# A change to a kernel

A Trainium2 kernel in raw Bass. Each change is traced through the code before it is run; then its result is given, and at the end why.

## The inputs

From the reference program:

~~~python
D_MODEL = 1024
BATCH = 1
SEQ = 256
DEPTH = 2
CHUNK = 64
GDN_HEADS = 4
GDN_DK = 128
GDN_DV = 128
CONV_K = 4
GDN_QK = GDN_HEADS * GDN_DK
GDN_V = GDN_HEADS * GDN_DV
CONV_CH = 2 * GDN_QK + GDN_V
SWA_Q_HEADS = 8
SWA_KV_HEADS = 2
SWA_HEAD_DIM = 64
SWA_Q = SWA_Q_HEADS * SWA_HEAD_DIM
SWA_KV = SWA_KV_HEADS * SWA_HEAD_DIM
WINDOW = 128
WINDOW_CHUNKS = WINDOW // CHUNK
ROT_DIM = SWA_HEAD_DIM // 4
ROPE_THETA = 500000.0
D_FF = 3584
N_EXPERTS = 8
TOP_K = 2
EPS = 1e-6
IN_SPLITS = (GDN_QK, GDN_QK, GDN_V, GDN_V, GDN_HEADS, GDN_HEADS,
             SWA_Q, SWA_KV, SWA_KV, D_MODEL, D_MODEL)
IN_WIDTH = sum(IN_SPLITS)
kernel_name = "hybrid_gdn_swa_moe_block"
~~~

The reference program's inputs, by name, type and shape:

~~~text
x: float32 [1, 256, 1024]
c: float32 [1, 1024]
positions: int32 [1, 256]
ada_w: float32 [2, 1024, 6144]
ada_b: float32 [2, 6144]
norm_mix_w: float32 [2, 1024]
norm_ffn_w: float32 [2, 1024]
w_in: float32 [2, 1024, 4872]
conv_w: float32 [2, 4, 1536]
a_log: float32 [2, 4]
dt_bias: float32 [2, 4]
gdn_norm_w: float32 [2, 128]
sinks: float32 [2, 8]
w_a_out: float32 [2, 512, 1024]
w_b_out: float32 [2, 512, 1024]
w_mix_out: float32 [2, 1024, 1024]
ffn_w_gate: float32 [1, 1024, 3584]
ffn_w_up: float32 [1, 1024, 3584]
ffn_w_down: float32 [1, 3584, 1024]
router_w: float32 [1, 1024, 8]
router_b: float32 [1, 8]
moe_w_gate: float32 [1, 8, 1024, 3584]
moe_w_up: float32 [1, 8, 1024, 3584]
moe_w_down: float32 [1, 8, 3584, 1024]
final_norm_w: float32 [1024]
~~~

## The kernel

This version passes the check below. Parts that the changes do not touch are left out, as marked.

~~~python
import math
from contextlib import ExitStack
import numpy as np
import concourse.bass as bass
from concourse import mybir
F32 = mybir.dt.float32
F32R = mybir.dt.float32r
BF16 = mybir.dt.bfloat16
I32 = mybir.dt.int32
ALU = mybir.AluOpType
ACT = mybir.ActivationFunctionType
AX = mybir.AxisListType
P = 128
EPS = 1e-6
NEG = -1e30
CHUNK = 64
ROPE_THETA = 500000.0
def build_program(nc, x, c, positions, ada_w, ada_b, norm_mix_w, norm_ffn_w, w_in, conv_w, a_log,
# ... lines 19 to 21 left out
    T = x.shape[1]
    L = ada_w.shape[0]
    KO = D // P
    TB = T // P
    NCH = T // CHUNK
    H = a_log.shape[1]
    DK = P
    NQH = sinks.shape[1]
    DH = CHUNK
    G = 2
    J = NQH // G
# ... lines 33 to 40 left out
    CTAPS = conv_w.shape[1]
# ... lines 42 to 69 left out
        for cc in range(2):
            units.append((("wb", l, cc), True))
        for cc in range(2):
# ... lines 73 to 118 left out
    def unit_dram(key):
        kind, l = key[0], key[1]
        if kind == "ada":
            q, kh = key[2:]
            return k_rows(ada_w[l, kh * 512:(kh + 1) * 512, q * 512:(q + 1) * 512]), 4
        if kind == "qkvz":
            return k_rows(w_in[l, :, key[2] * 256:(key[2] + 1) * 256]), 8
        if kind == "swq":
            return k_rows(w_in[l, key[2] * 512:(key[2] + 1) * 512, C_SWA:C_SWA + 512]), 4
        if kind == "swkv":
            return k_rows(w_in[l, :, C_SWA + 512:C_SWA + 768]), 8
        if kind == "gate":
            return k_rows(w_in[l, :, C_GATE + key[2] * 256:C_GATE + (key[2] + 1) * 256]), 8
        if kind == "wa":
            return k_rows(w_a_out[l, :, key[2] * 512:(key[2] + 1) * 512]), 4
        if kind == "mix":
            cc, kh = key[2:]
            return k_rows(w_mix_out[l, kh * 512:(kh + 1) * 512, cc * 512:(cc + 1) * 512]), 4
# ... lines 137 to 142 left out
    with ctx:
# ... lines 144 to 147 left out
        ps = [ctx.enter_context(nc.psum_tensor(f"bank{b}", [P, 512], F32)) for b in range(8)]
# ... lines 149 to 152 left out
        hT_hi = sb("hT_hi", [P, KO, T], F32R)
        hT_lo = sb("hT_lo", [P, KO, T], F32R)
        ident = sb("ident", [P, P])
# ... lines 156 to 180 left out
        egl = sb("egl", [P, H, NCH])
# ... lines 182 to 187 left out
        ob_hi = sb("ob_hi", [P, J, T], F32R, gm)
        ob_lo = sb("ob_lo", [P, J, T], F32R, gm)
        work = sb("work", [P, 17152], F32, gm)
        gm.close()
        def wk(at, *shape):
            n = int(np.prod(shape))
            v = work[:, at:at + n]
            if len(shape) == 2:
                return v.rearrange("p (a b) -> p a b", a=shape[0])
            if len(shape) == 3:
                return v.rearrange("p (a b c) -> p a b c", a=shape[0], b=shape[1])
            return v
# ... lines 200 to 225 left out
        LT = wk(14080, TB * H, P)
        AT = wk(15104, TB * H, P)
        U = wk(16128, TB * H, P)
        X = wk(8192, TB * H, P)
# ... lines 230 to 236 stand in the diff
        o_sq = wk(11008, H, T)
        o_r = wk(9216, H, T)
        y_sum = wk(0, KO, T)
        y_tmp = wk(11008, 4, T)
# ... lines 241 to 284 left out
        split_used = sem("split_used")
# ... lines 286 to 309 left out
        h_s = sem("h_ready")
# ... lines 311 to 332 left out
        lat_s = sem("la_ready")
# ... lines 334 to 345 left out
        vn_s = sem("vnew_ready")
        su_ps = sem("state_update_in_psum")
        st_s = sem("state_ready")
# ... lines 349 to 360 left out
        att_d = sem("attention_dve_read")
# ... lines 362 to 364 left out
        gate_s = sem("gates_ready")
# ... lines 366 to 411 left out
        for u, (key, _) in enumerate(units):
            level[u % RING] += 16 * (G if key[0] == "wb" else 1)
            landed_at.append(level[u % RING])
        COL_NM, COL_NF, COL_CONV = 0, L * KO, 2 * L * KO
# ... lines 416 to 420 left out
        NATT_D = att_reader.count("d")
        def att_freed(eng, l, t):
            r = att_reader[t]
            n = att_reader[:t + 1].count(r) + l * (NATT_A if r == "a" else NATT_D)
            eng.wait_ge(att_a if r == "a" else att_d, n)
        block = ctx.enter_context(nc.Block())
        @block.sync
        def _(sp):
# ... lines 429 to 441 left out
            def load(u):
                key = units[u][0]
# ... lines 444 to 574 left out
        def _(act):
# ... lines 576 to 581 left out
            def hi(n, u_wait, ring_slot, buf, free):
                act.wait_ge(landed[ring_slot], u_wait)
                if free is not None:
                    act.wait_ge(split_used, free)
                act.copy(w_hi[buf][:], ring[:, ring_slot, :]).then_inc(hi_ready, 1)
            def ahead(key, by=1):
                upto = min(s_of[key] + by, S0 - 1)
                while done[0] <= upto:
                    s = done[0]
                    u = u_of[split_keys[s]]
                    hi(s, landed_at[u], u % RING, buf_of[s], free_at[s])
                    done[0] += 1
            def product(key, by=1):
                ahead(key, by)
                act.wait_ge(split_used, s_of[key] + 1)
            def ada_copy(n, bank):
                act.wait_ge(ada_sum, n)
                act.copy(ada_rows[0:NQ, :], ps[bank][0:NQ, :]).then_inc(ada_row, 1)
# ... lines 600 to 608 left out
            def h_high(m, tmp):
                for kp in range(4):
                    act.wait_ge(hmod, 4 * m + kp + 1)
                    act.copy(hT_hi[:, 2 * kp:2 * kp + 2, :], tmp[:, 2 * kp:2 * kp + 2, :]).then_inc(h_hi_s, 1)
            act.wait_ge(cols_s, 1)
            act.activation(c_silu[:], cols[:, COL_C:COL_C + KO], ACT.Silu).then_inc(csil, 1)
            for l in range(L):
# ... lines 616 to 649 left out
                ahead(("qkvz", l, 7), 0)
# ... lines 651 to 687 left out
                def out_high(tb):
                    for g in range(G):
                        t = T_PV[tb] + g
                        att(t)
                        rows = slice(g * DH, (g + 1) * DH)
                        act.copy(ob_hi[rows, :, tb * P:(tb + 1) * P],
                                 ps[t % 4][rows, :].rearrange("p (j q) -> p j q", j=J)).then_inc(obh_s, 1)
                def exp_map(n, dst, banks):
                    for tb in range(TB):
                        act.wait_ge(maps, 4 * l + n)
                        act.activation(dst[tb], ps[banks + tb][:].rearrange("p (h c) -> p h c", h=H),
                                       ACT.Exp).then_inc(exps_s, 1)
                exp_map(2, [EG[:, :, tb * P:(tb + 1) * P] for tb in range(TB)], 6)
                turned_p(0)
# ... lines 702 to 714 stand in the diff
                    dst = (v_tok, k_tok)[n // 2][:, n % 2]
                    act.copy(dst.rearrange("p h d -> p (h d)"), ps[(6, 7, 4, 5)[n]][:]).then_inc(tok_s, 1)
                for n in range(NCH):
# ... lines 718 to 728 stand in the diff
                    ada_copy(2, 1)
                ahead(("wb", l, 1), 0)
                act.wait_ge(on_ps, l + 1)
                for n in range(2):
# ... lines 733 to 736 left out
                ahead(("wa", l, 0), 0)
                act.wait_ge(oaf, l + 1)
                act.copy(oa_hi[:], OT).then_inc(oa_h, 1)
                ahead(("wa", l, 1), 0)
                for cc in range(2):
                    ahead(("mix", l, cc, 0), 0)
                    act.wait_ge(y_sum_s, 2 * l + cc + 1)
                    act.copy(hT_hi[:, 4 * cc:4 * cc + 4, :], y_sum[:, 4 * cc:4 * cc + 4, :]).then_inc(y_hi_s, 1)
                ahead(("mix", l, 1, 1), 1)
                if l == 0:
# ... lines 747 to 754 left out
                    def f_high(i):
                        if i >= 2:
                            act.wait_ge(split_used, s_of[("fd", i - 2)] + 1)
                        act.wait_ge(fh_s, i + 1)
                        act.copy(f_hi[i % 2][:], f_h[:]).then_inc(fhh_s, 1)
                    for i in range(2 * FC):
                        f_silu(i)
                        ahead(("fu", i), 2)
# ... lines 763 to 765 left out
                    ahead(("qkvz", 1, 0), 0)
# ... lines 767 to 774 left out
            def copy_y(i):
                act.wait_ge(cb_ps, 4 * i + 1)
                act.wait_ge(split_used, S0 + MU * i)
                for n in range(2):
                    act.copy(e_y[:, n * 512:(n + 1) * 512], ps[6 + n][:]).then_inc(y_c, 1)
            with act.Fori(0, n_items) as i:
                def split(p):
                    act.wait_ge(landed[p % RING],
                                16 * (MU // RING) * i + (level[p % RING] + 16 * (p // RING + 1)))
                    act.wait_ge(split_used, MU * i + (S0 + p - NS_MOE + 1))
# ... lines 785 to 788 left out
                for p, (kind, fc, half) in enumerate(moe_units):
                    if p + 2 < MU:
                        split(p + 2)
                    if kind == "g" and half == 1:
                        act.wait_ge(split_used, MU * i + (S0 + p + 1))
# ... lines 794 to 796 left out
                    if f is not None:
                        act.wait_ge(mt_ps, FC * i + (f + 2))
                        act.wait_ge(split_used, MU * i + (S0 + (mp[("d", f - 2, 1)] + 1 if f >= 2 else 0)))
                        act.copy(h_hi[f % 2][:].rearrange("p a b -> p (a b)"), ps[4][:]).then_inc(mhh_s, 1)
                    if (kind, fc, half) == ("d", FC - 2, 1):
                        act.wait_ge(ga_s, 2 * i + 4)
                        act.wait_ge(split_used, MU * i + (S0 + mp[("u", FC - 1, 1)] + 1))
# ... lines 804 to 807 left out
        def _(pe):
            def by_token(o, xh, xl, wh, wl, start, stop):
                pe.matmul(o, xh, wh, start=start, stop=False)
                pe.matmul(o, xh, wl, start=False, stop=False)
                return pe.matmul(o, xl, wh, start=False, stop=stop)
            def by_channel(o, wh, wl, xh, xl, start, stop):
                pe.matmul(o, wh, xh, start=start, stop=False)
                pe.matmul(o, wh, xl, start=False, stop=False)
                return pe.matmul(o, wl, xh, start=False, stop=stop)
            def parts(key, k):
                pe.wait_ge(taken, u_of[key] + 1)
                b = buf_of[s_of[key]]
                return (w_hi[b][:].rearrange("p (k n) -> p k n", k=k),
                        w_lo[b][:].rearrange("p (k n) -> p k n", k=k))
            def ada_piece(l, q, bank, first, last):
                pe.wait_ge(taken, u_of[("ada", l, q, 1)] + 1)
                pe.matmul(ps[bank][0:NQ, :], pick[:, NQ - 1 - q:2 * NQ - 1 - q], ada_acc[:, (NQ * l + q) % 2, :],
                          start=first, stop=last).then_inc(ada_sum if last else ada_used, 1)
            def ada_turn(n, bank):
                pe.wait_ge(ada_row, n)
                for t in range(4):
                    ins = pe.transpose(ps[bank][:, NQ * t:NQ * (t + 1)], ada_rows[0:NQ, t * P:(t + 1) * P],
                                       ident[0:NQ, 0:NQ])
# ... lines 831 to 833 left out
            def turn_x(m, xn):
                pe.wait_ge(xn_s, 2 * m + 2)
                for kp in range(4):
                    for k in range(2):
                        for tb in range(TB):
# ... lines 839 to 854 stand in the diff
                    ins = pe.matmul(ps[banks[k]][:], ones[:],
                                    dg[:, 4 * k:4 * k + 4, :].rearrange("p a b -> p (a b)"), start=True, stop=True)
                ins.then_inc(gt_ps, 1)
            pe.wait_ge(consts, 1)
            pe.wait_ge(setup_in, SETUP_IN)
            pe.transpose(ps[0][:, 0:P], prm_a, ident[:])
            pe.transpose(ps[0][:, P:2 * P], prm_b, ident[:]).then_inc(prm_t, 1)
            for l in range(L):
                if l == 0:
                    pe.wait_ge(cols_s, 1)
                    for q in range(NQA):
                        ada_piece(0, q, 0, q == 0, q == NQA - 1)
                    ada_turn(1, 0)
                turn_x(2 * l, m_xn)
                def narrow(w, bank):
                    for ko in range(KO):
                        ins = pe.matmul(ps[bank][0:2 * H, 0:T], w[:, ko, :], m_tmp[:, ko, :],
                                        start=ko == 0, stop=ko == KO - 1)
# ... lines 873 to 878 left out
                for j in range(6):
                    if j >= 2:
                        pe.wait_ge(raw_s, 6 * l + j - 1)
                    two_blocks(("qkvz", l, j), j % 2, None if j else 2 * l)
                    if j == 0:
                        narrow(w_ba[:, l], 2)
                    if j == 1:
                        pe.wait_ge(bar_s, l + 1)
                        for tb in range(TB):
                            ins = pe.transpose(ps[2][:, 8 * tb:8 * tb + 8], ba_rows[0:2 * H, tokens(tb)],
                                               ident[0:2 * H, 0:2 * H])
# ... lines 890 to 893 left out
                for kh in range(2):
                    wh, wl = parts(("swq", l, kh), 4)
                    for tb in range(TB):
                        for kk in range(4):
                            ko = 4 * kh + kk
                            ins = by_token(ps[2 + tb][:], hT_hi[:, ko, tokens(tb)], hT_lo[:, ko, tokens(tb)],
                                           wh[:, kk, :], wl[:, kk, :], ko == 0, ko == KO - 1)
                    ins.then_inc(split_used, 1)
                l2(3)
                pe.wait_ge(raw_s, 6 * (l + 1))
                wh, wl = parts(("swkv", l), KO)
                for tb in range(TB):
                    for ko in range(KO):
                        ins = by_token(ps[tb][:, 0:2 * P], hT_hi[:, ko, tokens(tb)], hT_lo[:, ko, tokens(tb)],
                                       wh[:, ko, :], wl[:, ko, :], ko == 0, ko == KO - 1)
                ins.then_inc(split_used, 1)
                pe.wait_ge(sw_s, 6 * l + 2)
                for j in (6, 7):
                    two_blocks(("qkvz", l, j), j - 4)
# ... lines 913 to 918 left out
                for t in (0, 1):
                    b = step(t)
                    for jj in range(2):
                        for tb in range(TB):
                            j = 2 * t + jj
                            ins = pe.transpose(b[:, jj * T + tb * P:jj * T + (tb + 1) * P],
                                               a_qk[:, tb, 2 * j:2 * j + 2, :].rearrange("p g d -> p (g d)"), ident[:])
# ... lines 926 to 928 left out
                for tb in range(TB):
                    ins = pe.transpose(b[:, tb * P:(tb + 1) * P],
                                       a_qk[:, tb, NQH:NQH + G, :].rearrange("p g d -> p (g d)"), ident[:])
                ins.then_inc(att_ps, 1)
                pe.wait_ge(att_a, NATT_A * l + 3)
                def scores(tb):
                    keys, per = P * (tb + 1), 4 // (tb + 1)
                    for n in range(NQH // per):
                        t = T_SCORE[tb] + n
                        b = step(t)
                        for m in range(per):
                            h = n * per + m
                            g, j = divmod(h, J)
                            rows = slice(g * DH, (g + 1) * DH)
                            ins = pe.matmul(b[:, m * keys:(m + 1) * keys], a_qT[rows, j, tokens(tb)],
                                            a_kT[rows, 0:keys], start=True, stop=True)
                        ins.then_inc(att_ps, 1)
                def turn_p(tb):
                    pe.wait_ge(pn_s, TB * l + tb + 1)
                    for n in range(2 * (tb + 1)):
                        b = step(T_TURN[tb] + n)
                        for m in range(4):
                            h, kb = divmod(4 * n + m, tb + 1)
                            ins = pe.transpose(b[:, m * P:(m + 1) * P], a_s[tb][:, h, tokens(kb)], ident[:])
# ... lines 953 to 963 left out
                def spread(lhsT, rows, banks):
                    for tb in range(TB):
                        ins = pe.matmul(ps[banks + tb][:], lhsT, rows[:, tb, :], start=True, stop=True)
# ... lines 967 to 985 left out
                ins.then_inc(lat, 1)
                pe.wait_ge(exps_s, 6 * l + 6)
                for tb in range(TB):
                    for h in range(H):
# ... lines 990 to 1001 stand in the diff
                        if lev > 1:
                            pe.wait_ge(xx_s, 10 * l + 2 * (lev - 2) + tb + 1)
                        for h in range(H):
                            n = tb * H + h
# ... lines 1006 to 1016 stand in the diff
                        for n in range(4):
                            if n == 2:
                                pe.wait_ge(u_s, 10 * (l + 1))
                            src = (vT, kT)[n // 2]
                            for h in range(H):
                                ins = pe.transpose(ps[(6, 7, 4, 5)[n]][:, h * P:(h + 1) * P],
                                                   src[:, h, tokens(n % 2)], ident[:])
                            ins.then_inc(tok_ps, 1)
                    for tb in range(TB):
                        pe.wait_ge(u_s, 10 * l + 2 * (lev - 1) + tb + 1)
                        for h in range(H):
                            n = tb * H + h
                            if lev < 5:
                                pe.matmul(ps[6 + tb][:, h * P:(h + 1) * P], XT[:, n, :], U[:, n, :],
                                          start=True, stop=True)
                            ins = pe.matmul(ps[2 + tb][:, h * P:(h + 1) * P], U[:, n, :], XT[:, n, :],
                                            start=True, stop=True)
# ... lines 1034 to 1049 stand in the diff
                        pe.wait_ge(vn_s, NCH * l + n)
                    for h in range(H):
# ... lines 1052 to 1086 stand in the diff
                for n in range(2):
                    ins = pe.matmul(ps[4 + n][:], ones[:], o_sq[:, 2 * n:2 * n + 2, :].rearrange("p a b -> p (a b)"),
                                    start=True, stop=True)
                ins.then_inc(on_ps, 1)
                pe.wait_ge(gate_s, 8 * (l + 1))
                if l == 0:
                    pe.wait_ge(ada_s, 2)
                branch("wb", 1, (0, 1), ob_hi, ob_lo)
# ... lines 1095 to 1097 left out
                branch("wa", 0, (6, 7), oa_hi, oa_lo)
                branch("wa", 1, (4, 5), oa_hi, oa_lo)
                pe.wait_ge(yb_s, 4 * l + 2)
                pe.wait_ge(gt_s, 2 * l + 1)
                for kh in range(2):
                    pe.wait_ge(y_s, 2 * l + kh + 1)
                    for cc in range(2):
                        wh, wl = parts(("mix", l, cc, kh), 4)
                        for tb in range(TB):
                            for kk in range(4):
                                ko = 4 * kh + kk
                                ins = by_token(ps[2 * cc + tb][:], hT_hi[:, ko, tokens(tb)], hT_lo[:, ko, tokens(tb)],
                                               wh[:, kk, :], wl[:, kk, :], ko == 0, ko == KO - 1)
                        ins.then_inc(split_used, 1)
                if l == 0:
                    turn_x(1, f_xn)
                    def f_down(i):
                        wh, wl = parts(("fd", i), 2)
                        pe.wait_ge(fhl_s, i + 1)
                        for tb in range(TB):
                            for hf in range(2):
                                for ft in range(2):
                                    cs = slice(hf * 512, (hf + 1) * 512)
                                    ins = by_token(ps[4 + 2 * tb + hf][:], f_hi[i % 2][:, ft, tokens(tb)],
                                                   f_lo[i % 2][:, ft, tokens(tb)], wh[:, ft, cs], wl[:, ft, cs],
                                                   i == 0 and ft == 0, i == 2 * FC - 1 and ft == 1)
                        ins.then_inc(split_used, 1)
                    for i in range(2 * FC):
                        if i:
                            pe.wait_ge(fs_s, i)
                        two_blocks(("fg", i), 0, None if i else 1)
                        if i:
                            pe.wait_ge(fh_s, i)
                        two_blocks(("fu", i), 1)
                        if i:
                            f_down(i - 1)
                        if i < NQ:
                            ada_piece(1, i, 3, i == 0, i == NQ - 1)
# ... lines 1136 to 1142 left out
            for ko in range(KO):
                if ko % 2 == 0:
                    pe.wait_ge(hmod, 4 * 3 + ko // 2 + 1)
                ins = pe.matmul(ps[2][0:E, 0:T], w_router[:, ko, :], e_tmp[:, ko, :], start=ko == 0, stop=ko == KO - 1)
            ins.then_inc(logit_ps, 1)
            pe.wait_ge(lgr_s, 1)
            for tb in range(TB):
                ins = pe.transpose(ps[2][:, E * tb:E * (tb + 1)], e_y[0:E, tokens(tb)], ident[0:E, 0:E])
# ... lines 1151 to 1158 left out
            def gather(piece, done):
                pe.wait_ge(ga_s, done)
                for k in range(4):
                    for tb in range(TB):
                        ko = 4 * piece + k
                        ins = pe.matmul(ps[5][:, k * P:(k + 1) * P], e_xn[:, tb, ko * P:(ko + 1) * P],
# ... lines 1165 to 1180 left out
            with pe.Fori(0, n_items) as i:
                for p, (kind, fc, half) in enumerate(moe_units):
                    b = p % NS_MOE
                    pe.wait_ge(taken, MU * i + (U0 + p + 1))
                    if kind in "gu":
                        if p == 0:
                            pe.wait_ge(xg_s, i + 1)
                        if half == 0:
                            pe.wait_ge(ms_s if kind == "g" else mh_s, FC * i + max(fc, 1))
                        wh, wl = (w[b][:].rearrange("p (k n) -> p k n", k=4) for w in (w_hi, w_lo))
                        bank = ps[2 * (fc % 2) + (kind == "u")]
                        for kk in range(4):
                            ko = 4 * half + kk
                            ins = by_token(bank[:], xg_hi[:, ko, :], xg_lo[:, ko, :], wh[:, kk, :], wl[:, kk, :],
                                           ko == 0, ko == KO - 1)
                    else:
                        if half == 0:
# ... lines 1198 to 1200 left out
                        wh, wl = (w[b][:].rearrange("p (k n) -> p k n", k=2) for w in (w_hi, w_lo))
                        for hf in range(2):
                            for ft in range(2):
                                f = 2 * half + ft
                                cs = slice(hf * 512, (hf + 1) * 512)
                                ins = by_token(ps[6 + hf][:], h_hi[fc % 2][:, f, :], h_lo[fc % 2][:, f, :],
                                               wh[:, ft, cs], wl[:, ft, cs], fc == 0 and f == 0,
                                               fc == FC - 1 and f == 3)
                    ins.then_inc(split_used, 1)
# ... lines 1210 to 1234 left out
        def _(dve):
# ... lines 1236 to 1247 left out
            def take(u):
                key = units[u][0]
# ... lines 1250 to 1282 left out
            def ahead(key, by=1):
                take_upto(u_of[split_keys[min(s_of[key] + by, S0 - 1)]])
            def product(key, by=1):
                ahead(key, by)
                dve.wait_ge(split_used, s_of[key] + 1)
# ... lines 1288 to 1293 left out
            def modulate(m, tmp, parts=True):
# ... lines 1295 to 1298 left out
                def low(kp):
                    dve.wait_ge(h_hi_s, 4 * m + kp + 1)
                    two = slice(2 * kp, 2 * kp + 2)
                    dve.tensor_tensor(hT_lo[:, two, :], tmp[:, two, :], f32(hT_hi[:, two, :]),
                                      ALU.subtract).then_inc(h_s, 1)
                for kp in range(4):
                    dve.wait_ge(xnT, 4 * m + kp + 1)
                    for k in range(2):
                        ko = 2 * kp + k
# ... lines 1308 to 1350 left out
            def ada_columns(n, l, bank, q0, q1):
                dve.wait_ge(ada_ps, n)
                dve.tensor_tensor(adac[:, l, 4 * q0:4 * q1].rearrange("p (q t) -> p q t", t=4),
                                  ps[bank][:, 0:48].rearrange("p (t q) -> p q t", t=4)[:, q0:q1],
# ... lines 1355 to 1359 left out
            for l in range(L):
# ... lines 1361 to 1366 left out
                ahead(("qkvz", l, 0), 1)
                dve.memset(raw[0][:, :, 0:PAD], 0.0)
                link(dve.memset(raw[1][:, :, 0:PAD], 0.0))
                for j in range(6):
                    ahead(("qkvz", l, j), 1)
# ... lines 1372 to 1388 left out
                    for tap in range(CTAPS):
                        for t in range(2):
                            cc = COL_CONV + l * CTAPS * 12 + tap * 12 + 2 * j + t
                            src = raw[j % 2][:, t, tap:tap + T]
                            if tap == 0:
                                ins = dve.tensor_scalar(cv[j % 2][:, t, :], src, cols[:, cc:cc + 1], None, ALU.mult)
                            else:
                                dve.wait_ge(dve_c, at[t])
                                ins = dve.scalar_tensor_tensor(cv[j % 2][:, t, :], src, cols[:, cc:cc + 1],
# ... lines 1398 to 1402 left out
                ahead(("qkvz", l, 7), 0)
# ... lines 1404 to 1415 left out
                for rows, mask, src in ((g_rows[0], ident, 1), (g_rows[1], after_blk, 5), (g_rows[2], incl_blk, 5)):
                    for tb in range(TB):
                        ins = dve.tensor_tensor(rows[:, tb, :].rearrange("p (h c) -> p h c", h=H),
# ... lines 1419 to 1421 left out
                def evacuate(tb):
                    keys, per = P * (tb + 1), 4 // (tb + 1)
                    am, sm = (am0, am1)[tb], smax[:, tb]
                    for n in range(NQH // per):
                        t = T_SCORE[tb] + n
                        dve.wait_ge(att_ps, NTASK * l + t + 1)
                        dve.scalar_tensor_tensor(a_s[tb][:, n * per:(n + 1) * per, :],
                                                 ps[t % 4][:].rearrange("p (h k) -> p h k", h=per), float(DH) ** -0.5,
                                                 wide(am[:], [P, per, keys], 1), ALU.mult, ALU.add).then_inc(att_d, 1)
                    dve.wait_ge(att_d, NATT_D * l + (2, 6)[tb])
# ... lines 1432 to 1442 left out
                def out_low(tb):
                    for g in range(G):
                        rows = slice(g * DH, (g + 1) * DH)
                        dve.wait_ge(obh_s, 4 * l + 2 * tb + g + 1)
                        dve.tensor_tensor(ob_lo[rows, :, tb * P:(tb + 1) * P],
                                          ps[(T_PV[tb] + g) % 4][rows, :].rearrange("p (j q) -> p j q", j=J),
                                          f32(ob_hi[rows, :, tb * P:(tb + 1) * P]), ALU.subtract).then_inc(att_d, 1)
# ... lines 1450 to 1460 left out
                    take_upto(u_of[("ada", 0, 4, 0)])
                out_low(0)
                if l == 0:
                    take_upto(u_of[("ada", 0, 5, 0)])
# ... lines 1465 to 1470 stand in the diff
                    for tb in range(TB):
                        heads = slice(tb * H, (tb + 1) * H)
                        ins = dve.tensor_tensor(dst[:, heads, :], ps[4 + 2 * n + tb][:].rearrange("p (h c) -> p h c", h=H),
                                                decay[:, heads, :], ALU.mult)
                    ins.then_inc(lat_s, 1)
                eye = wide(ident[:], [P, TB * H, P], 1)
                dve.wait_ge(lat_s, 2 * l + 2)
                link(dve.tensor_tensor(U, LT, wide(lev_mask[:, 6, :], [P, TB * H, P], 1), ALU.mult))
                link(dve.tensor_tensor(XT, eye, U, ALU.subtract))
# ... lines 1480 to 1492 stand in the diff
                        if lev > 1:
# ... lines 1494 to 1499 stand in the diff
                    if lev == 3:
                        dve.tensor_tensor(KB, KB, EG, ALU.mult)
                    if lev == 4:
                        dve.tensor_tensor(qT, qT, EG, ALU.mult).then_inc(kgb_s, 1)
                    for tb in range(TB):
                        heads = slice(tb * H, (tb + 1) * H)
                        dve.wait_ge(xu_ps, 10 * l + 2 * (lev - 1) + tb + 1)
                        if lev < 5:
# ... lines 1508 to 1512 left out
                for n in range(NCH):
                    tb, par = divmod(n, 2)
                    rows = slice(par * CHUNK, (par + 1) * CHUNK)
                    if n:
                        dve.wait_ge(ks_ps, 3 * l + n)
# ... lines 1518 to 1534 stand in the diff
                        got = ps[banks[n]][:].rearrange("p (a b) -> p a b", a=2)
                        gate = gate_sb[:, 8 * br + 4 * cc + 2 * n:8 * br + 4 * cc + 2 * n + 2, :]
                        ins = dve.tensor_tensor(to[:, 2 * n:2 * n + 2, :], got, gate, ALU.mult)
                    ins.then_inc(yb_s, 1)
                ahead(("wb", l, 0), 0)
# ... lines 1540 to 1542 left out
                dve.wait_ge(gate_s, 8 * (l + 1))
                dve.wait_ge(o_ps, NCH * (l + 1))
                gate_diag(2 * l + 1, l, 2, m_dg)
                gated(1, 0, (2, 3), y_sum[:, 0:4, :])
                ahead(("wb", l, 1), 0)
# ... lines 1548 to 1551 left out
                ahead(("wa", l, 0), 0)
# ... lines 1553 to 1555 left out
                ahead(("wa", l, 1), 0)
                gate_copy(2 * l + 1, m_gt, (2, 3))
                for cc in range(2):
                    half = slice(4 * cc, 4 * cc + 4)
                    if cc:
                        dve.wait_ge(y_sum_s, 2 * l + 1)
                    gated(0, cc, ((6, 7), (4, 5))[cc], y_tmp)
                    dve.wait_ge(yb_s, 4 * l + 3 + cc)
                    dve.tensor_tensor(y_sum[:, half, :], y_sum[:, half, :], y_tmp, ALU.add).then_inc(y_sum_s, 1)
                    ahead(("mix", l, cc, 0), 0)
                    dve.wait_ge(y_hi_s, 2 * l + cc + 1)
                    dve.tensor_tensor(hT_lo[:, half, :], y_sum[:, half, :], f32(hT_hi[:, half, :]),
                                      ALU.subtract).then_inc(y_s, 1)
                for cc in range(2):
                    product(("mix", l, cc, 1), 1 - cc)
                    cs = slice(cc * 512, (cc + 1) * 512)
                    at = []
                    for tb in range(TB):
                        at.append(mark(dve.tensor_tensor(m_xt[:, 2 * cc + tb, :], ps[2 * cc + tb][:], m_gt[:, cs],
                                                         ALU.mult)))
                    for tb in range(TB):
                        dve.wait_ge(dve_c, at[tb])
                        dve.tensor_tensor(xs[:, tb, cs], xs[:, tb, cs], m_xt[:, 2 * cc + tb, :],
                                          ALU.add).then_inc(mix_s, 1)
                if l == 0:
                    ahead(("fg", 0), 0)
                dve.wait_ge(mix_s, 4 * (l + 1))
                if l == 0:
                    norm(1, f_xn)
                    modulate(1, f_tmp)
                    for i in range(2 * FC):
                        ahead(("fg", i), 2)
# ... lines 1588 to 1609 left out
                    ahead(("qkvz", 1, 0), 0)
# ... lines 1611 to 1661 left out
            def gathered(piece, n):
                dve.wait_ge(ga_ps, n)
                for k in range(4):
                    ko = 4 * piece + k
# ... lines 1666 to 1704 left out
            with dve.Fori(0, n_items) as i:
# ... lines 1706 to 1711 left out
                for p, (kind, fc, half) in enumerate(moe_units):
# ... lines 1713 to 1721 left out
                    if kind == "u" and half == 1:
                        dve.wait_ge(ms_s, FC * i + (fc + 2))
                        dve.wait_ge(split_used, MU * i + (S0 + p + 1))
# ... lines 1725 to 1763 left out
def kernel(**inputs):
# ... lines 1765 to 1767 left out
    arrays, args = {}, []
    for name in INPUTS:
        a = np.ascontiguousarray(inputs[name])
        arrays[f"in_{name}_dram"] = a
        args.append(nc.dram_tensor(f"in_{name}_dram", a.shape, mybir.dt.from_np(a.dtype),
                                   kind="ExternalInput").ap())
    shape = tuple(inputs["x"].shape)
    args.append(nc.dram_tensor("out_dram", shape, F32, kind="ExternalOutput").ap())
# ... lines 1776 to 1778 left out
~~~

## The check

Each version is built for the chip and then run in the instruction-level simulator with its race detector on. The run must end, and the outputs must be finite and agree with the reference within bounds. A version can fail by a data race, a semaphore race, a deadlock, NaN or inf, wrong values, a read of memory that it has not written, or a refusal by the build. The simulator fills memory that was never written with NaN and refuses most reads of bytes that still belong to an earlier tile.

## Change 1, to the kernel above

~~~diff
--- before.py
+++ after.py
@@ -230,7 +230,7 @@
         XT = wk(9216, TB * H, P)
         v_tok = wk(12032, TB, H, P)
         k_tok = wk(13056, TB, H, P)
-        state = wk(14080, H, P)
+        states = [wk(14080, H, P), wk(16640, H, P)]
         resid = wk(14592, H, P)
         v_new = wk(16128, H, P)
         OT = wk(8192, H, T)
@@ -702,13 +702,14 @@
                 out_high(0)
                 exp_map(3, [ED[:, :, tb * P:(tb + 1) * P] for tb in range(TB)], 4)
                 turned_p(1)
+                ahead(("gate", l, 0), 0)
                 exp_map(4, [X[:, tb * H:(tb + 1) * H, :] for tb in range(TB)], 6)
                 out_high(1)
                 def gate(j):
                     product(("gate", l, j))
                     act.activation(gate_sb[:, 2 * j:2 * j + 2, :].rearrange("p a b -> p (a b)"),
                                    ps[0][:], ACT.Sigmoid).then_inc(gate_s, 1)
-                for j in range(5):
+                for j in range(6):
                     gate(j)
                 for n in range(4):
                     act.wait_ge(tok_ps, 4 * l + n + 1)
@@ -718,11 +719,14 @@
                     rows = slice((n % 2) * CHUNK, (n % 2 + 1) * CHUNK)
                     act.wait_ge(vn_ps, NCH * l + n + 1)
                     act.copy(v_new[rows].rearrange("p h d -> p (h d)"), ps[5][rows, :]).then_inc(vn_s, 1)
+                    if n == 0:
+                        ahead(("gate", l, 7), 0)
+                    if n in (1, 2):
+                        gate(5 + n)
+                        ahead(("wb", l, 0), 0)
                     act.wait_ge(o_ps, NCH * l + n + 1)
                     act.copy(OT[:, :, n * CHUNK:(n + 1) * CHUNK],
                              ps[7][:, 0:H * CHUNK].rearrange("p (h c) -> p h c", h=H)).then_inc(o_s, 1)
-                    if n < 3:
-                        gate(5 + n)
                 act.wait_ge(o_s, NCH * (l + 1))
                 act.activation(o_sq, OT, ACT.Square).then_inc(osq_s, 1)
                 if l == 0:
@@ -839,16 +843,19 @@
                             ins = pe.transpose(ps[4 + kp][:, k * T + tb * P:k * T + (tb + 1) * P],
                                                xn[:, tb, (2 * kp + k) * P:(2 * kp + k + 1) * P], ident[:])
                     ins.then_inc(xnT, 1)
+            def one_block(key, bank, t, m=None):
+                wh, wl = parts(key, KO)
+                for ko in range(KO):
+                    if m is not None and t == 0 and ko % 2 == 0:
+                        pe.wait_ge(h_s, 4 * m + ko // 2 + 1)
+                    ins = by_channel(ps[bank][:, t * T:(t + 1) * T], wh[:, ko, t * P:(t + 1) * P],
+                                     wl[:, ko, t * P:(t + 1) * P], hT_hi[:, ko, :], hT_lo[:, ko, :],
+                                     ko == 0, ko == KO - 1)
+                if t == 1:
+                    ins.then_inc(split_used, 1)
             def two_blocks(key, bank, m=None):
-                wh, wl = parts(key, KO)
                 for t in range(2):
-                    for ko in range(KO):
-                        if m is not None and t == 0 and ko % 2 == 0:
-                            pe.wait_ge(h_s, 4 * m + ko // 2 + 1)
-                        ins = by_channel(ps[bank][:, t * T:(t + 1) * T], wh[:, ko, t * P:(t + 1) * P],
-                                         wl[:, ko, t * P:(t + 1) * P], hT_hi[:, ko, :], hT_lo[:, ko, :],
-                                         ko == 0, ko == KO - 1)
-                ins.then_inc(split_used, 1)
+                    one_block(key, bank, t, m)
             def gate_row(n, dg, banks):
                 pe.wait_ge(gtd_s, n)
                 for k in range(2):
@@ -990,12 +997,16 @@
                         ins = pe.matmul(ps[6 + tb][:, h * P:(h + 1) * P], kT[:, h, tokens(tb)],
                                         qT[:, h, tokens(tb)], start=True, stop=True)
                 ins.then_inc(lat, 1)
-                pe.wait_ge(lat_s, 2 * l + 2)
+                pe.wait_ge(att_d, NATT_D * (l + 1))
+                one_block(("gate", l, 0), 0, 0)
+                pe.wait_ge(lat_s, 2 * l + 1)
                 for tb in range(TB):
                     for h in range(H):
-                        ins = pe.transpose(ps[6 + tb][:, h * P:(h + 1) * P], LT[:, tb * H + h, :], ident[:])
+                        ins = pe.transpose(ps[2 + tb][:, h * P:(h + 1) * P], LT[:, tb * H + h, :], ident[:])
                 ins.then_inc(l0_ps, 1)
-                pe.wait_ge(att_d, NATT_D * (l + 1))
+                one_block(("gate", l, 0), 0, 1)
+                if l == 0:
+                    ada_piece(0, 4, 1, True, False)
                 pe.wait_ge(inv0, l + 1)
                 for lev in range(1, 6):
                     for tb in range(TB):
@@ -1006,11 +1017,10 @@
                             ins = pe.matmul(ps[4 + tb][:, h * P:(h + 1) * P], LT[:, n, :], X[:, n, :],
                                             start=True, stop=True)
                         ins.then_inc(u_ps, 1)
-                    if lev > 1:
-                        pe.wait_ge(gate_s, 8 * l + lev - 1)
-                    two_blocks(("gate", l, lev - 1), 0)
-                    if l == 0 and lev < 5:
-                        ada_piece(0, 3 + lev, 1, lev == 1, False)
+                    pe.wait_ge(gate_s, 8 * l + lev)
+                    two_blocks(("gate", l, lev), 0)
+                    if l == 0 and lev != 2:
+                        ada_piece(0, {1: 5, 3: 6, 4: 7, 5: 8}[lev], 1, False, False)
                     if lev == 5:
                         pe.wait_ge(kgb_s, l + 1)
                         pe.wait_ge(xx_s, 10 * l + 8)
@@ -1034,16 +1044,37 @@
                         ins.then_inc(xu_ps, 1)
                 pe.wait_ge(xx_s, 10 * (l + 1))
                 pe.wait_ge(tok_s, 4 * (l + 1))
+                def half_branch(name, cc, banks, xh, xl, half):
+                    wh, wl = parts((name, l, cc), 4)
+                    for t in (2 * half, 2 * half + 1):
+                        for k in range(4):
+                            ins = by_channel(ps[banks[half]][:, (t % 2) * T:(t % 2 + 1) * T],
+                                             wh[:, k, t * P:(t + 1) * P], wl[:, k, t * P:(t + 1) * P],
+                                             xh[:, k, :], xl[:, k, :], k == 0, k == 3)
+                    if half == 1:
+                        ins.then_inc(split_used, 1)
+                def branch(*args):
+                    half_branch(*args, 0)
+                    half_branch(*args, 1)
                 for n in range(NCH):
                     tb, par = divmod(n, 2)
                     rows = slice(par * CHUNK, (par + 1) * CHUNK)
                     here = slice(n * CHUNK, (n + 1) * CHUNK)
+                    state = states[n % 2]
+                    def meanwhile(t):
+                        if n in (1, 2):
+                            if t == 0:
+                                pe.wait_ge(gate_s, 8 * l + 5 + n)
+                            one_block(("gate", l, 5 + n), 0, t)
+                        if n == 3:
+                            half_branch("wb", 0, (2, 3), ob_hi, ob_lo, t)
                     if n > 0:
                         pe.wait_ge(st_s, 3 * l + n)
                         for h in range(H):
                             ins = pe.matmul(ps[4][rows, h * P:(h + 1) * P], KB[:, h, here], state[:, h, :],
                                             start=True, stop=True)
                         ins.then_inc(ks_ps, 1)
+                        meanwhile(0)
                         pe.wait_ge(res_s, 3 * l + n)
                     src = resid[rows] if n else v_tok[rows, tb]
                     if n:
@@ -1052,35 +1083,25 @@
                         ins = pe.matmul(ps[5][rows, h * P:(h + 1) * P], XT[rows, tb * H + h, rows], src[:, h, :],
                                         start=True, stop=True)
                     ins.then_inc(vn_ps, 1)
+                    meanwhile(1)
+                    pe.wait_ge(vn_s, NCH * l + n + 1)
+                    if n < NCH - 1:
+                        for h in range(H):
+                            ins = pe.matmul(ps[6][:, h * P:(h + 1) * P], k_tok[rows, tb, h, :], v_new[rows, h, :],
+                                            start=True, stop=True)
+                        ins.then_inc(su_ps, 1)
                     if n:
                         pe.wait_ge(o_s, NCH * l + n)
-                    pe.wait_ge(vn_s, NCH * l + n + 1)
                     for h in range(H):
                         o = ps[7][:, h * CHUNK:(h + 1) * CHUNK]
                         if n:
                             pe.matmul(o, state[:, h, :], qT[:, h, here], start=True, stop=False)
                         ins = pe.matmul(o, v_new[rows, h, :], AT[rows, tb * H + h, rows], start=n == 0, stop=True)
                     ins.then_inc(o_ps, 1)
-                    if n < NCH - 1:
-                        for h in range(H):
-                            ins = pe.matmul(ps[6][:, h * P:(h + 1) * P], k_tok[rows, tb, h, :], v_new[rows, h, :],
-                                            start=True, stop=True)
-                        ins.then_inc(su_ps, 1)
-                        pe.wait_ge(gate_s, 8 * l + 5 + n)
-                        two_blocks(("gate", l, 5 + n), 0)
-                        if l == 0:
-                            ada_piece(0, 8 + n, 1, False, False)
+                    if l == 0 and n in (0, 2):
+                        ada_piece(0, 9 + n // 2, 1, False, False)
                 if l == 0:
                     ada_piece(0, 11, 1, False, True)
-                def branch(name, cc, banks, xh, xl):
-                    wh, wl = parts((name, l, cc), 4)
-                    for t in range(4):
-                        for k in range(4):
-                            ins = by_channel(ps[banks[t // 2]][:, (t % 2) * T:(t % 2 + 1) * T],
-                                             wh[:, k, t * P:(t + 1) * P], wl[:, k, t * P:(t + 1) * P],
-                                             xh[:, k, :], xl[:, k, :], k == 0, k == 3)
-                    ins.then_inc(split_used, 1)
-                branch("wb", 0, (2, 3), ob_hi, ob_lo)
                 if l == 0:
                     ada_turn(2, 1)
                 pe.wait_ge(osq_s, l + 1)
@@ -1465,6 +1486,7 @@
                 dve.wait_ge(exps_s, 6 * l + 6)
                 link(dve.tensor_tensor(XT, X, wide(before_blk[:], [P, TB * H, P], 1), ALU.mult))
                 link(dve.tensor_tensor(X, X, wide(incl_blk[:], [P, TB * H, P], 1), ALU.mult))
+                ahead(("gate", l, 0), 0)
                 out_low(1)
                 for n, (dst, decay) in enumerate(((LT, XT), (AT, X))):
                     dve.wait_ge(lat, 2 * l + n + 1)
@@ -1480,13 +1502,12 @@
                 dve.wait_ge(l0_ps, l + 1)
                 for tb in range(TB):
                     ins = dve.tensor_tensor(U[:, tb * H:(tb + 1) * H, :],
-                                            ps[6 + tb][:].rearrange("p (h c) -> p h c", h=H),
+                                            ps[2 + tb][:].rearrange("p (h c) -> p h c", h=H),
                                             wide(lev_mask[:, 0, :], [P, H, P], 1), ALU.mult)
                 link(ins)
                 dve.tensor_tensor(X, eye, U, ALU.subtract).then_inc(inv0, 1)
-                ahead(("gate", l, 0), 0)
+                ahead(("gate", l, 1), 0)
                 for lev in range(1, 6):
-                    ahead(("gate", l, lev - 1), 1)
                     for tb in range(TB):
                         heads = slice(tb * H, (tb + 1) * H)
                         dve.wait_ge(u_ps, 10 * l + 2 * (lev - 1) + tb + 1)
@@ -1494,6 +1515,7 @@
                             dve.wait_ge(xu_ps, 10 * l + 2 * (lev - 2) + tb + 1)
                         dve.tensor_tensor(U[:, heads, :], ps[4 + tb][:].rearrange("p (h c) -> p h c", h=H),
                                           wide(lev_mask[:, lev, :], [P, H, P], 1), ALU.mult).then_inc(u_s, 1)
+                    ahead(("gate", l, lev + 1), 0)
                     if lev == 2:
                         dve.tensor_tensor(kT, kT, ED, ALU.mult)
                         dve.tensor_copy(egl[:], EG.rearrange("p h (n c) -> p h n c", c=CHUNK)[:, :, :, CHUNK - 1])
@@ -1518,17 +1540,21 @@
                         dve.tensor_tensor(resid[rows].rearrange("p h d -> p (h d)"),
                                           v_tok[rows, tb].rearrange("p h d -> p (h d)"), ps[4][rows, :],
                                           ALU.subtract).then_inc(res_s, 1)
+                    if n == 0:
+                        ahead(("gate", l, 7), 0)
                     if n < NCH - 1:
+                        state, after = states[n % 2], states[(n + 1) % 2]
                         dve.wait_ge(su_ps, 3 * l + n + 1)
                         if n == 0:
-                            dve.tensor_copy(state.rearrange("p h d -> p (h d)"), ps[6][:]).then_inc(st_s, 1)
+                            dve.tensor_copy(after.rearrange("p h d -> p (h d)"), ps[6][:]).then_inc(st_s, 1)
                         else:
                             dve.wait_ge(st_s, 3 * l + n)
                             for h in range(H):
-                                ins = dve.scalar_tensor_tensor(state[:, h, :], state[:, h, :], egl[:, h, n:n + 1],
+                                ins = dve.scalar_tensor_tensor(after[:, h, :], state[:, h, :], egl[:, h, n:n + 1],
                                                                ps[6][:, h * P:(h + 1) * P], ALU.mult, ALU.add)
                             ins.then_inc(st_s, 1)
-                        ahead(("gate", l, 6 + n) if n < 2 else ("wb", l, 0), 0)
+                        if n == 1:
+                            ahead(("wb", l, 0), 0)
                 def gated(br, cc, banks, to):
                     product((("wa", "wb")[br], l, cc), 0)
                     for n in range(2):
~~~

### Trace

1. The hunks in order.
 - `states` gains a second view at 16640. `state` stays at 14080.
 - ACT calls `ahead(("gate", l, 0), 0)` before `exp_map(4)`. It runs gates 0..5 before the token copies and gates 6 and 7 inside the chunk loop, after the `v_new` copy and before `o_ps`.
 - PE splits `two_blocks` into `one_block`.
 - PE runs gate 0 around the `LT` transposes, which move from banks 6/7 to 2/3 and wait for `lat_s` 2l+1. Gates 1..5 go in the levels, and ada pieces are renumbered.
 - The chunk loop on PE interleaves gates 6 and 7 and `wb` 0 (banks 2, 3), and puts `su_ps` before `o_ps`.
 - DVE moves its `ahead` calls, reads banks 2/3 for `U`, and alternates states.

2. Space for the new view. `H*P` is 512, so `wk(16640, H, P)` covers 16640..17152, exactly the end of `work`. `v_new` is 16128..16640, so they do not overlap. Both lie in `U` (16128..17152). Does PE still read `U`? DVE writes `states[1]` after `su_ps` 3l+1, issued on PE after the level-5 `U` matmuls. The Trainium skill's TensorE page says MATMULs complete in program order. Closed.

3. State values by chunk.
 - n=0: DVE copies bank 6 into `states[1]`, `st_s` 3l+1.
 - n=1: PE reads `states[1]`; DVE waits `st_s` 3l+1, reads `states[1]` and writes `states[0]` (the old `LT` bytes, whose PE reads precede `su_ps`).
 - n=2: PE reads `states[0]`; DVE writes `states[1]` after `su_ps` 3l+3.
 - n=3: PE reads `states[1]`.

 Can the n=2 write hit PE's n=1 output read of `states[1]`? Those matmuls precede the n=2 `su` matmuls on PE. The earlier `su` at n=1 lets DVE write only `states[0]`, which PE last read as `LT`. The double view covers the reorder.

4. Bank 6: `su` at n is preceded by `st_s` 3l+n, which follows DVE's read at n-1. At n=0, `tok_s` 4(l+1) covers ACT's token read. Bank 7 is guarded by `o_s` NCH·l+n. Bank 5: PE waits `vn_s` for n before moving to n+1. Bank 4: `res_s` 3l+n. `v_new` rows for n=2 are written after `vn_ps`, behind PE's n=0 reads. No unordered access.

5. `LT` transposes. PE first waits `att_d` = `NATT_D*(l+1)`, which includes the last `out_low(1)`, itself behind `obh_s` from ACT's `out_high(1)`. Banks 0..3 are therefore free of attention readers. `lat_s` 2l+1 marks `LT` written. Is 2l+2 needed? Only for banks 6/7, which the AT product reads; they are next written at level 1 behind `inv0`, after DVE's AT work. DVE reads `ps[2 + tb]` for `U` before `inv0`, and level 1 overwrites banks 2/3 after it. The read moved with the write.

6. Could PE's early `att_d` wait hang? DVE needs `exps_s` 6l+6, then takes gate 0, then runs `out_low(1)`. ACT converts gate 0 before `exp_map(4)`, so `hi_ready` is supplied before `exps_s` reaches six. `maps` and `lat` are issued by PE before this wait. The cycle does not form.

7. Gate 0 in bank 0: `t=0` completes columns 0..255 and its group before transposes in other banks; `t=1` starts columns 256..511. Per the Trainium skill's PSUM page, the start clears bits over the bank, not data, and the first half needs no more accumulation. `split_used` rises once, at `t == 1`. Piece 4 starts bank 1 after `att_d`, and later pieces use `start` False. Both sound.

8. Gate counts. Level lev waits `gate_s` 8l+lev and writes gate lev: at lev 1, gate 0 has been read; at lev 5, gates 0..4. ACT's `gate(5)` follows before the token copies, and PE's lev 5 product precedes the token transposes. n=1 waits 8l+6 and writes gate 6; n=2 waits 8l+7 and writes gate 7. ACT reads gate 6 after `vn_s` of n=1, and PE's next need is n=2. The final wait 8(l+1) is reached by gate 7.

9. Takes versus conversions. At level lev DVE takes gate lev+1 after `u_s`; ACT converts it in `product(gate lev)` before waiting for that product. At n=0, DVE takes gate 7; ACT converts it after `vn_s`, before `o_ps`. At n=1, DVE takes `wb` 0; ACT converts it after gate 6, whose product PE finishes before waiting `vn_s`, and ACT has already issued that copy after `vn_ps`. DVE posts `st_s` 3l+2 before this take. If buffers number two, `wb` 0 needs gate 6 used, which holds. The buffer and ring counts are in left-out lines; two or more buffers suffice.

10. Ada pieces: 4 before the levels; 5, 6, 7, 8 at levels 1, 3, 4, 5; 9 at n=0; 10 at n=2; 11 last. Each occurs once, in order, with one `ada_sum`. `ada_acc` has two slots, so ada q needs piece q-2.
 - While DVE takes gates 2, 3, 4, 5, 6, 7, PE can reach pieces 5, 5, 6, 7, 8, 9, permitting ada through 7, 7, 8, 9, 10, 11.
 - The old schedule permitted 7, 8, 9, 9, 10, 11.

 Is ada 8 listed before gate 3, or ada 9 before gate 4? The unit order is left out. The old waits only prove ada 6 before gate 3, ada 7 before gate 4, and ada 8 before gate 6. Supply holds: piece 5 needs a unit before gate 2, pieces 6 and 7 before gates 4 and 5, piece 8 before gate 6. All are taken without waiting for that same piece. No cycle is shown, but this stays as residual doubt.

11. `wb` 0 at n=3. Banks 2/3 were last read by DVE in level 5, covered by `xx_s` 10(l+1). `ob_lo` is covered by `att_d`. Half 0 fills bank 2, half 1 bank 3, then `split_used` rises after gate 7's, in key order. DVE reads these banks after `product(("wb", l, 0), 0)`. `half_branch` receives `name, cc, banks, xh, xl, half` in matching order, and `branch(*args)` keeps its later callers valid.

12. The riskiest new access is DVE's `states[1]` write at n=2 against PE's n=1 output read; `su_ps` 3l+3 closes it. The other risk is the two-slot ada order against hidden units, where the printed lines give no failing cycle. The forecast is a pass.

Verdict before the run: it passes the check (chance of passing: 82 in 100).

### Result

The version passed the check.

## Why change 1 passed

A near version deadlocked:

~~~text
DeadlockException: Deadlock detected!
simulate(): machine quiescent with 37 timeline(s) still parked — deadlock:
  core 0 I-1114: parked on SemWait { wait: SyncWait { sync_type: semaphore, id: 180, ant_name: Some("swa_copied"), wait_mode: sem_ge_imm, wait_value: Some(12), wait_reg: None }, receive_overhead_ns: 35 }
  core 0 I-1354: parked on SemWait { wait: SyncWait { sync_type: semaphore, id: 168, ant_name: Some("vnew_in_psum"), wait_mode: sem_ge_imm, wait_value: Some(2), wait_reg: None }, receive_overhead_ns: 8 }
[cut]
~~~

From that version to this one:

~~~diff
--- before.py
+++ after.py
@@ -720,6 +720,9 @@
                     act.wait_ge(vn_ps, NCH * l + n + 1)
                     act.copy(v_new[rows].rearrange("p h d -> p (h d)"), ps[5][rows, :]).then_inc(vn_s, 1)
+                    if n == 0:
+                        ahead(("gate", l, 7), 0)
                     if n in (1, 2):
                         gate(5 + n)
+                        ahead(("wb", l, 0), 0)
                     act.wait_ge(o_ps, NCH * l + n + 1)
                     act.copy(OT[:, :, n * CHUNK:(n + 1) * CHUNK],
~~~

The tightest spot is chunk 0. DVE now runs `ahead(("gate", l, 7), 0)` before its `su_ps` wait and before it posts `st_s` 3l+1. That take needs ACT's high part of gate 7. `gate(5)` converts only one key ahead, gate 6. ACT's own `ahead(("gate", l, 7), 0)` under `if n == 0:` supplies gate 7 before ACT moves on to chunk 1.

The near version lacks that line, so gate 7 would be converted only inside `gate(6)`, after ACT's chunk-1 `vn_ps` wait. The cycle is: ACT waits `vn_ps`, PE waits `st_s` 3l+1 before its chunk-1 work, and DVE waits for gate 7's high part. I-1354, parked on `vnew_in_psum` for 2, matches `NCH * l + n + 1` with l=0, n=1. The PE and DVE waits are likely, since the message is cut. I-1114, wanting `swa_copied` 12, is likely a layer-1 waiter downstream.

The added `ahead(("wb", l, 0), 0)` guards a second, similar cycle (not run). DVE takes `wb` 0 at n=1. Without the line ACT converts it in `gate(7)`, after `vn_ps` 3, which needs DVE's chunk-2 `res_s`.

The rule comes from the code: a take must not precede, in the dependency chain, the conversion it needs.

On a chip. No chip run of this version is shown, and a pass in the simulator leaves that open.

The trace in hindsight. Step 9 decided it: "At n=0, DVE takes gate 7; ACT converts it after `vn_s`, before `o_ps`", and the same for `wb` 0 after gate 6. Those are the two supplies the near version lacks. Step 12 ranked the `states[1]` write and the ada order as the main risks and did not name this handoff.

Recounting gives `states[1]` at 16640..17152, gate waits 8l+1 to 8l+7, and ada permits 7, 7, 8, 9, 10, 11 against 7, 8, 9, 9, 10, 11.

Step 9 rested on left-out buffer and ring counts, step 10 on the left-out unit order, and step 6 partly on left-out `maps` lines. The pass settles these doubts for this run in the simulator.

To carry over. When weight takes on one engine are moved earlier in a chunk loop, check for each take that the converting engine issues its conversion before its next wait that depends, through the others, on the taking engine's following increment.
